# MoE down-projection weight sums fed from PSUM copies, weight differences shared between the Pool and Vector engines, and latent squares pre-added before the ones-matmul

A Trainium2 kernel in raw Bass, reviewed for correctness before it was run.

## The reference

~~~python
import jax, jax.numpy as jnp
from jax import lax
import numpy as np
D_MODEL = 1024
BATCH = 1
SEQ = 128
DEPTH = 2
DEC_BATCH = 1
DEC_SEQ = 128
PAST_LEN = 128
GRID_W = 64
N_HEADS = 4
QK_NOPE = 128
QK_ROPE = 64
V_DIM = 128
Q_LORA = 384
KV_LORA = 256
POOL_W = 512
POOL_GROUPS = 4
POOL_WINDOWS = (2, 4, 8, 16)
POOL_CH = POOL_W // POOL_GROUPS
D_MIX = N_HEADS * V_DIM + POOL_W
D_IN = Q_LORA + KV_LORA + QK_ROPE + POOL_W
D_FF = 2816
N_EXPERTS = 8
TOP_K = 2
D_FF_EXPERT = 3584
N_DENSE = (DEPTH + 1) // 2
N_MOE = DEPTH // 2
ROPE_BASE = 10000.0
EPS = 1e-6
Q_BLOCK = 128
kernel_name = "hymba_mla_pool_prefix_dit_step"
def rmsnorm(x, g):
    xf = x.astype(jnp.float32)
    y = xf * lax.rsqrt(jnp.mean(xf * xf, axis=-1, keepdims=True) + EPS)
    return (y * g.astype(jnp.float32)).astype(x.dtype)
def ada_params(cond, w_ada, b_ada):
    m = jax.nn.silu(cond) @ w_ada + b_ada
    return jnp.split(m[..., None, :], 6, axis=-1)
def modulate(h, shift, scale):
    return h * (1.0 + scale) + shift
def rope_2d_tables(n_tok):
    t = jnp.arange(n_tok)
    rows = (t // GRID_W).astype(jnp.float32)
    cols = (t % GRID_W).astype(jnp.float32)
    half = QK_ROPE // 2
    freqs = ROPE_BASE ** (-jnp.arange(0, half, 2, dtype=jnp.float32) / half)
    ang_r = rows[:, None] * freqs
    ang_c = cols[:, None] * freqs
    ang = jnp.concatenate([ang_r, ang_r, ang_c, ang_c], axis=-1)
    return jnp.cos(ang), jnp.sin(ang)
def rotate_half_axial(x):
    xr = x.reshape(x.shape[:-1] + (2, 2, QK_ROPE // 4))
    return jnp.concatenate([-xr[..., 1:, :], xr[..., :1, :]], axis=-2).reshape(x.shape)
def apply_rope(x, cos, sin):
    xf = x.astype(jnp.float32)
    return (xf * cos + rotate_half_axial(xf) * sin).astype(x.dtype)
def mixer_inputs(h, w_in, q_norm_g, kv_norm_g, w_uq):
    b, s, _ = h.shape
    proj = h @ w_in
    cq, ckv_raw, kpe, u = jnp.split(proj, [Q_LORA, Q_LORA + KV_LORA, Q_LORA + KV_LORA + QK_ROPE], axis=-1)
    q = (rmsnorm(cq, q_norm_g) @ w_uq).reshape(b, s, N_HEADS, QK_NOPE + QK_ROPE)
    ckv = rmsnorm(ckv_raw, kv_norm_g)
    return q[..., :QK_NOPE], q[..., QK_NOPE:], ckv, kpe, u
def expand_kv(ckv, w_ukv):
    b, s, _ = ckv.shape
    kv = (ckv @ w_ukv).reshape(b, s, N_HEADS, QK_NOPE + V_DIM)
    return kv[..., :QK_NOPE], kv[..., QK_NOPE:]
def mla_attend(q_nope, q_pe, k_nope, k_pe, v):
    b, sq = q_nope.shape[:2]
    nb = sq // Q_BLOCK
    scale = (QK_NOPE + QK_ROPE) ** -0.5
    def block(qs):
        qn, qp = qs
        s = (jnp.einsum('bqhd,bkhd->bhqk', qn, k_nope, preferred_element_type=jnp.float32)
             + jnp.einsum('bqhr,bkr->bhqk', qp, k_pe, preferred_element_type=jnp.float32))
        p = jax.nn.softmax(s * scale, axis=-1).astype(v.dtype)
        return jnp.einsum('bhqk,bkhd->bqhd', p, v)
    def to_blocks(t):
        return t.reshape((b, nb, Q_BLOCK) + t.shape[2:]).swapaxes(0, 1)
    o = lax.map(block, (to_blocks(q_nope), to_blocks(q_pe)))
    return o.swapaxes(0, 1).reshape(b, sq, N_HEADS * V_DIM)
def multiscale_pool(u):
    b, s, _ = u.shape
    ug = u.reshape(b, s, POOL_GROUPS, POOL_CH).astype(jnp.float32)
    cs = jnp.concatenate([jnp.zeros((b, 1, POOL_GROUPS, POOL_CH), jnp.float32), jnp.cumsum(ug, axis=1)], axis=1)
    t = jnp.arange(s)
    outs = []
    for g, w in enumerate(POOL_WINDOWS):
        lo = jnp.maximum(t - w // 2, 0)
        hi = jnp.minimum(t + w // 2, s)
        cnt = (hi - lo).astype(jnp.float32)[None, :, None]
        outs.append((cs[:, hi, g] - cs[:, lo, g]) / cnt - ug[:, :, g])
    return jnp.stack(outs, axis=2).astype(u.dtype)
def mixer_output(attn, u, w_pool, pool_scale, w_out):
    b, s = attn.shape[:2]
    pooled = jnp.einsum('bsgc,gcd->bsgd', multiscale_pool(u), w_pool).reshape(b, s, POOL_W) * pool_scale
    return jnp.concatenate([attn, pooled], axis=-1) @ w_out
def swiglu(h, w_gate, w_up, w_down):
    return (jax.nn.silu(h @ w_gate) * (h @ w_up)) @ w_down
def moe_swiglu(h, w_router, we_gate, we_up, we_down):
    b, s, d = h.shape
    x = h.reshape(b * s, d)
    logits = (x @ w_router).astype(jnp.float32)
    top_v, top_i = lax.top_k(logits, TOP_K)
    top_w = jax.nn.softmax(top_v, axis=-1)
    gates = jnp.sum(jax.nn.one_hot(top_i, N_EXPERTS, dtype=jnp.float32) * top_w[..., None], axis=1).astype(h.dtype)
    y = jnp.zeros_like(x)
    for e in range(N_EXPERTS):
        y = y + gates[:, e:e + 1] * swiglu(x, we_gate[e], we_up[e], we_down[e])
    return y.reshape(b, s, d)
def channel_mixer(l, h, ffn_w_gate, ffn_w_up, ffn_w_down, moe_w_router, moe_w_gate, moe_w_up, moe_w_down):
    j = l // 2
    if l % 2 == 0:
        return swiglu(h, ffn_w_gate[j], ffn_w_up[j], ffn_w_down[j])
    return moe_swiglu(h, moe_w_router[j], moe_w_gate[j], moe_w_up[j], moe_w_down[j])
def setup_inputs(seed: int = 0) -> dict:
    key = jax.random.key(seed)
    ks = iter(jax.random.split(key, 32))
    f32 = jnp.float32
    def nrm(shape, fan_in, mult=1.0):
        return jax.random.normal(next(ks), shape, f32) * (mult * fan_in ** -0.5)
    def gain(shape):
        return 1.0 + 0.02 * jax.random.normal(next(ks), shape, f32)
    return {
        "x_prompt": jax.random.normal(next(ks), (BATCH, SEQ, D_MODEL), f32),
        "x_sample": jax.random.normal(next(ks), (DEC_BATCH, DEC_SEQ, D_MODEL), f32),
        "c": jax.random.normal(next(ks), (DEC_BATCH, D_MODEL), f32),
        "cache_ckv": jax.random.normal(next(ks), (DEC_BATCH, DEPTH, PAST_LEN, KV_LORA), f32),
        "cache_kpe": jax.random.normal(next(ks), (DEC_BATCH, DEPTH, PAST_LEN, QK_ROPE), f32),
        "c_ctx": jax.random.normal(next(ks), (D_MODEL,), f32),
        "norm1_g": gain((DEPTH, D_MODEL)),
        "norm2_g": gain((DEPTH, D_MODEL)),
        "w_ada": nrm((DEPTH, D_MODEL, 6 * D_MODEL), D_MODEL, 0.5),
        "b_ada": 0.02 * jax.random.normal(next(ks), (DEPTH, 6 * D_MODEL), f32),
        "w_in": nrm((DEPTH, D_MODEL, D_IN), D_MODEL),
        "q_norm_g": gain((DEPTH, Q_LORA)),
        "kv_norm_g": gain((DEPTH, KV_LORA)),
        "w_uq": nrm((DEPTH, Q_LORA, N_HEADS * (QK_NOPE + QK_ROPE)), Q_LORA),
        "w_ukv": nrm((DEPTH, KV_LORA, N_HEADS * (QK_NOPE + V_DIM)), KV_LORA),
        "w_pool": nrm((DEPTH, POOL_GROUPS, POOL_CH, POOL_CH), POOL_CH),
        "pool_scale": gain((DEPTH, POOL_W)),
        "w_out": nrm((DEPTH, D_MIX, D_MODEL), D_MIX),
        "ffn_w_gate": nrm((N_DENSE, D_MODEL, D_FF), D_MODEL),
        "ffn_w_up": nrm((N_DENSE, D_MODEL, D_FF), D_MODEL),
        "ffn_w_down": nrm((N_DENSE, D_FF, D_MODEL), D_FF),
        "moe_w_router": nrm((N_MOE, D_MODEL, N_EXPERTS), D_MODEL),
        "moe_w_gate": nrm((N_MOE, N_EXPERTS, D_MODEL, D_FF_EXPERT), D_MODEL),
        "moe_w_up": nrm((N_MOE, N_EXPERTS, D_MODEL, D_FF_EXPERT), D_MODEL),
        "moe_w_down": nrm((N_MOE, N_EXPERTS, D_FF_EXPERT, D_MODEL), D_FF_EXPERT),
        "final_norm_g": gain((D_MODEL,)),
    }
def reference(x_prompt, x_sample, c, cache_ckv, cache_kpe, c_ctx,
              norm1_g, norm2_g, w_ada, b_ada, w_in, q_norm_g, kv_norm_g, w_uq, w_ukv,
              w_pool, pool_scale, w_out, ffn_w_gate, ffn_w_up, ffn_w_down,
              moe_w_router, moe_w_gate, moe_w_up, moe_w_down, final_norm_g):
    n_lat = x_sample.shape[1]
    cos, sin = rope_2d_tables(n_lat)
    xc, xl = x_prompt, x_sample
    new_ckv, new_kpe = [], []
    for l in range(DEPTH):
        sh1, sc1, g1, sh2, sc2, g2 = ada_params(c_ctx, w_ada[l], b_ada[l])
        h = modulate(rmsnorm(xc, norm1_g[l]), sh1, sc1)
        q_nope, q_pe, ckv, kpe, u = mixer_inputs(h, w_in[l], q_norm_g[l], kv_norm_g[l], w_uq[l])
        k_nope, v = expand_kv(ckv, w_ukv[l])
        attn = mla_attend(q_nope, q_pe, k_nope, kpe, v)
        xc = xc + g1 * mixer_output(attn, u, w_pool[l], pool_scale[l], w_out[l])
        h = modulate(rmsnorm(xc, norm2_g[l]), sh2, sc2)
        xc = xc + g2 * channel_mixer(l, h, ffn_w_gate, ffn_w_up, ffn_w_down,
                                     moe_w_router, moe_w_gate, moe_w_up, moe_w_down)
        new_ckv.append(ckv)
        new_kpe.append(kpe)
        sh1, sc1, g1, sh2, sc2, g2 = ada_params(c, w_ada[l], b_ada[l])
        h = modulate(rmsnorm(xl, norm1_g[l]), sh1, sc1)
        q_nope, q_pe, ckv_lat, kpe_lat, u = mixer_inputs(h, w_in[l], q_norm_g[l], kv_norm_g[l], w_uq[l])
        q_pe = apply_rope(q_pe, cos[:, None, :], sin[:, None, :])
        kpe_lat = apply_rope(kpe_lat, cos, sin)
        ckv_all = jnp.concatenate([ckv_lat, cache_ckv[:, l].astype(ckv_lat.dtype)], axis=1)
        kpe_all = jnp.concatenate([kpe_lat, cache_kpe[:, l].astype(kpe_lat.dtype)], axis=1)
        k_nope, v = expand_kv(ckv_all, w_ukv[l])
        attn = mla_attend(q_nope, q_pe, k_nope, kpe_all, v)
        xl = xl + g1 * mixer_output(attn, u, w_pool[l], pool_scale[l], w_out[l])
        h = modulate(rmsnorm(xl, norm2_g[l]), sh2, sc2)
        xl = xl + g2 * channel_mixer(l, h, ffn_w_gate, ffn_w_up, ffn_w_down,
                                     moe_w_router, moe_w_gate, moe_w_up, moe_w_down)
    y_prompt = rmsnorm(xc, final_norm_g)
    y_sample = rmsnorm(xl, final_norm_g)
    new_ckv_arr = jnp.stack(new_ckv, axis=1)
    new_kpe_arr = jnp.stack(new_kpe, axis=1)
    return (y_prompt, y_sample, new_ckv_arr, new_kpe_arr)
_drawn_inputs = setup_inputs
def setup_inputs(seed=0):
    import zlib
    import numpy as np
    out = dict(_drawn_inputs(seed))
    spreads = {}
    factors = {'cache_kpe': 3.466,
     'norm1_g': 2.874,
     'norm2_g': 3.145,
     'q_norm_g': 7.433,
     'kv_norm_g': 2.89,
     'pool_scale': 5.742,
     'final_norm_g': 2.796}
    for name, (base, spread) in spreads.items():
        noise = np.random.default_rng([zlib.crc32(name.encode()), seed]).standard_normal(out[name].shape)
        drawn = base * np.exp(spread * noise) if base else spread * noise
        out[name] = __import__('jax').numpy.asarray(drawn.astype(out[name].dtype))
    for name, factor in factors.items():
        out[name] = (out[name] * factor).astype(out[name].dtype)
    return out
~~~

## The kernel before

This version passed the check below.

Parts that the change does not touch are left out, as marked.

~~~python
import itertools
import numpy as np
import concourse.bass as bass
from concourse import mybir
from contextlib import ExitStack
D = 1024
T = 128
DEPTH = 2
PAST = 128
GRID_W = 64
NH = 4
NOPE = 128
ROPE = 64
VD = 128
QL = 384
KL = 256
POOL_WINDOWS = (2, 4, 8, 16)
NG = len(POOL_WINDOWS)
POOL_W = 512
FF = 2816
NE = 8
FE = 3584
EPS = 1e-6
ROPE_BASE = 10000.0
KD = D // 128
KQ = QL // 128
KK = KL // 128
N2 = 2 * T
ADA = 6 * D
ADA_CHUNK = 512
ADA_COLS = 4 * ADA_CHUNK
ADA_GROUPS = ADA // ADA_COLS
ADA_ITEMS = KD * ADA_GROUPS
FC = 256
FSTEPS = FF // FC
SLOTS = 7
SLOT = 2048
PIECE = 1024
PIECES = 7
CAP = 96
ROUNDS = -(-N2 // CAP)
E_WIDTH = (512, 384)
E_COL = (0, 2048)
NSTEP = len(E_WIDTH)
SG = CAP // 32
assert sum(4 * w for w in E_WIDTH) == FE
GATE_BANKS, UP_BANKS = (0, 1, 2), (3, 4, 5)
DOWN = ((0, 0, 0, 6, 0), (0, 1, 0, 6, 1), (0, 2, 0, 6, 2), (0, 2, 1, 6, 3),
        (1, 0, 0, 6, 0), (1, 1, 0, 6, 1), (1, 2, 0, 6, 2), (1, 2, 1, 6, 3),
        (0, 0, 1, 7, 0), (0, 1, 1, 7, 1), (1, 0, 1, 7, 2), (1, 1, 1, 7, 3))
G_ORDER = ((0, 1, 2), (2, 0, 1))
DOWN_PLACE = {"m1": (5, 2), "m2": (6, 0), "m3": (7, 0), "m4": (6, 1), "m5": (7, 1), "m6": (7, 3), "m7": (5, 3),
              "h0a": (5, 0), "h0b": (6, 3), "h0c": (6, 2), "h1a": (5, 1), "h1b": (7, 2)}
DOWN_TURNS = (("m2", "m5", "m1", "m6", "m3", "m4", "h0c", "m7", "h0a", "h1a", "h1b"),
              ("h0b", "m2", "m5", "m1", "m6", "m3", "m4", "h1b", "m7", "h0a", "h1a"),
              ("m1", "h0b", "m2", "m5", "h1b", "m6", "m3", "m4", "h1b", "m7", "h0a"),
              ("m5", "m1", "m6", "m2", "m4", "h0c", "m7", "m3", "h1a", "h1b", "h0b"))
BLOCKS = sum(E_WIDTH) // 64
DOWN_ORDER = [(n, x, name) for n in range(BLOCKS) for x, name in enumerate(DOWN_TURNS[n % 4])]
DOWN_BEGINS = {next((n, x) for n, x, b in DOWN_ORDER if b == a) for a in DOWN_PLACE}
DOWN_ENDS = {max((n, x) for n, x, b in DOWN_ORDER if b == a) for a in DOWN_PLACE}
W_SUMS = 3
W_PLACES = 4
H_BLOCKS = 8
ROWS_BANK_FIRST = 5
GATHER_BANK = 0
FIRST_BANK = 6
TOGETHER = 4
GROUPS = {0: (1, 2, 3), 3: (4, 5, 6, 7)}
def gathers_before(e, rnd):
    if rnd:
        return 1 + 2 * len(GROUPS) + NE * (rnd - 1) + e + 1
    return 1 + 2 * sum(e >= group[0] for group in GROUPS.values())
COMBINE = ((0, 0, 6), (1, 0, 7), (0, 1, 6), (1, 1, 7))
COMBINE_END = ((0, 0, 0), (1, 0, 1), (0, 1, 2), (1, 1, 3))
PLACES_BANKS = (6, 7)
ROWS_KEPT = CAP * (NE - 1)
def combines_before(k):
    return k - (NE - 1)
X_BANK = {(0, 0): 4, (1, 0): 7, (0, 1): 1, (1, 1): 2}
GATE_BANK = {(0, 0): 3, (0, 1): 5, (1, 0): 6, (1, 1): 0}
SUMS = (0, 3, 5, 5, 7)
PAD = 8
TP = T + 2 * PAD
C_ID, C_ROT, C_COS, C_SIN, C_TRI, C_IOTA, C_CNT = (128 * i for i in range(7))
C_COLS = C_CNT + NG * 128
V_BADA, V_N1, V_N2 = 0, 96, 112
V_FIN, V_PS, V_QG, V_KG, V_CC, V_C = (128 + i for i in (0, 8, 16, 22, 26, 34))
V_B_ROWS = 42
def constants():
# ... lines 91 to 105 left out
    out[:, C_COS:C_COS + 128] = np.tile(np.cos(ang), (2, 1))
    out[:, C_SIN:C_SIN + 128] = np.tile(np.sin(ang), (2, 1))
# ... lines 108 to 113 left out
DIRECT = ("cache", "uq", "ukv", "pool", "ada")
IN_COLS = ((0, 256), (256, 512), (512, QL + KL + ROPE), (704, 960), (960, 1216))
HALF_COLS = ((0, 512), (512, QL + KL + ROPE), (704, 1216))
HK = KD // 2
HALF_PIECE = (0, 0, 1, 1, 2, 3, 4, 4, 5, 5)
HALF_OFFSET = (0, 128, 0, 128, 0, 0, 0, 128, 0, 128)
HALF_PIECES = 6
IN_LAST, IN_LATENTS = (5, 4), (4, 2)
FIRST_ITEMS = KD // 2
ADA_PLACES = {
# ... lines 124 to 126 left out
ADA_BEGIN = dict(zip(ADA_PLACES, itertools.accumulate(ADA_PLACES.values(), initial=0)))
assert sum(ADA_PLACES.values()) == DEPTH * ADA_ITEMS
ROWS_BANK = 6
TURNED_BANK = (7, 7, 7, 7, 7, 5)
SCORES_BANK = (4, 5, 2, 3)
POOL_BANK = (0, 1)
HEADS_BANK = (5, 4)
OUT_BANK = (7, 1, 0, 3)
TURNED_P = (0, 4, 2, 3)
SPLIT_AHEAD = (2, 4)
# ... lines 137 to 160 left out
STREAM = stream()
ITEM = {x: n for n, x in enumerate(STREAM)}
# ... lines 163 to 166 left out
def first(kind, l, j):
    return PIECE0[ITEM[kind, l, j]]
def end(kind, l, j):
    return PIECE0[ITEM[kind, l, j] + 1]
def within(kind, l, j):
    return PIECE0[min(ITEM[kind, l, j] + SLOTS + 1, N0)]
TRANSFERS = {"cache": 3}
_count = [0] * SLOTS
ARRIVED = []
# ... lines 176 to 178 left out
DIRECT_USED = {("cache", 0): 1, ("uq", 0): 2, ("uq", 1): 2, ("pool", 0): 3, ("ukv", 0): 4}
# ... lines 180 to 182 left out
EXPERT = expert_items()
E_ITEM = {x: i for i, x in enumerate(EXPERT)}
E_ITEMS = len(EXPERT)
ESLOTS = 14
RING = ESLOTS * SLOT
E_SIZE = [SLOT if what == "d" else 4 * E_WIDTH[s] for what, s, _ in EXPERT]
E_BEGIN = [sum(E_SIZE[:i]) for i in range(E_ITEMS)]
E_TURNS = sum(E_SIZE) // RING
assert sum(E_SIZE) == E_TURNS * RING
assert all(a // RING == (a + n - 1) // RING for a, n in zip(E_BEGIN, E_SIZE))
E_PLACE = [a % RING for a in E_BEGIN]
E_FIRST = sum(a < RING for a in E_BEGIN)
assert E_BEGIN[:E_FIRST] == [SLOT * i for i in range(E_FIRST)]
E_SECOND = [i for i in range(1, E_ITEMS) if E_PLACE[i - 1] // SLOT == E_PLACE[i] // SLOT]
def arrival(i):
    return ESLOTS + E_SECOND.index(i) if i in E_SECOND else E_PLACE[i] // SLOT
E_SEM = [arrival(i) for i in range(E_ITEMS)]
SEMS = max(E_SEM) + 1
# ... lines 201 to 204 left out
E_ARRIVED = [16 * sum(E_SEM[x] == E_SEM[i] for x in range(i + 1)) for i in range(E_ITEMS)]
E_PER_SEM = [16 * E_SEM.count(x) for x in range(SEMS)]
MOE_ARRIVED = _count + [0] * (SEMS - SLOTS)
def program(nc, ins, consts, y_prompt, y_sample, new_ckv, new_kpe, y_rows):
# ... lines 209 to 212 left out
    ALU = mybir.AluOpType
    ACT = mybir.ActivationFunctionType
    AX = mybir.AxisListType
    SCALE = float(NOPE + ROPE) ** -0.5
    ctx = ExitStack()
    with ctx:
# ... lines 219 to 223 left out
        def sem(name):
            return ctx.enter_context(nc.semaphore(name))
# ... lines 226 to 301 left out
        P = P1[:, :, :, :].bitcast(f32)
        token_rows_at = place_at[0]
        PT = sb("PT", 128, NE, 2, 128, dt=f32r)
# ... lines 305 to 332 left out
        h_s4 = (hm[:, :, 384:384 + 16 * n0].rearrange("p a (j t) -> p a j t", t=32), sg[:, :, 384:384 + 32 * n1 // SG].rearrange("p a (j t) -> p a j t", t=32))
        def quarters(n):
            w = ering[:, E_PLACE[E_ITEM["d", 0, 0] + n]:E_PLACE[E_ITEM["d", 0, 0] + n] + SLOT].rearrange("p (r n) -> p r n", r=2)
            return w[:, 0, 0:512], w[:, 0, 512:1024], w[:, 1, 0:512], w[:, 1, 512:1024]
        def arrived_quarters(eng, k, n):
            i = E_ITEM["d", 0, 0] + n
            eng.wait_ge(in_slot[E_SEM[i]], k * E_PER_SEM[E_SEM[i]] + (MOE_ARRIVED[E_SEM[i]] + E_ARRIVED[i]))
# ... lines 340 to 342 left out
        ps = ctx.enter_context(nc.psum_tensor("ps", [128, 8, 512], f32))
# ... lines 344 to 348 left out
        vecT_done, vecT_ready, ident_in = sem("vecT_done"), sem("vecT_ready"), sem("ident_in")
        xT_done, x_ready = sem("xT_done"), sem("x_ready")
        silu_ready, ada_used = sem("silu_ready"), sem("ada_used")
        mrow_ready, modT_done, mod_ready, amod_ready = (sem(x) for x in ("mrow_ready", "modT_done", "mod_ready", "amod_ready"))
        sums_ready, pool_sums_ready = sem("sums_ready"), sem("pool_sums_ready")
        sq_ready, ss_done, rt_ready, rs_ready, rs_done = (sem(x) for x in ("sq_ready", "ss_done", "rt_ready", "rs_ready", "rs_done"))
        rqk_ready, rqk_done = sem("rqk_ready"), sem("rqk_done")
        normed, h_ready, h_last_ready = sem("normed"), sem("h_ready"), sem("h_last_ready")
        hxh_ready, hx_ready = sem("hxh_ready"), sem("hx_ready")
        rows_first_ready, mod_first_turned, mod_first_ready, amod_first_ready = (sem(x) for x in ("rows_first_ready", "mod_first_turned", "mod_first_ready", "amod_first_ready"))
        hxh_first_ready, hx_begun = sem("hxh_first_ready"), sem("hx_begun")
        cacheT_ready, kv_done = sem("cacheT_ready"), sem("kv_done")
        u_ready, sqqk_ready, ssqk_done, kpe_rot_done = (sem(x) for x in ("u_ready", "sqqk_ready", "ssqk_done", "kpe_rot_done"))
        rtqk_ready, qkvn_ready, kpe_ready = (sem(x) for x in ("rtqk_ready", "qkvn_ready", "kpe_ready"))
        qraw_ready, qpe_rot_done, qpe_ready = (sem(x) for x in ("qraw_ready", "qpe_rot_done", "qpe_ready"))
        k_ready, v_ready, s_done, nmx_ready, p_ready, pn_ready = (sem(x) for x in ("k_ready", "v_ready", "s_done", "nmx_ready", "p_ready", "pn_ready"))
        pT_done, pT_low_ready, pT_high_ready, o_done, oh_ready, ol_ready = (sem(x) for x in ("pT_done", "pT_low_ready", "pT_high_ready", "o_done", "oh_ready", "ol_ready"))
        pool_ready, pooledh_ready, pooledl_ready = (sem(x) for x in ("pool_ready", "pooledh_ready", "pooledl_ready"))
        kv_outT_done, kv_out_ready, stored = (sem(x) for x in ("kv_outT_done", "kv_out_ready", "stored"))
        fsg_ready, fh_ready, fxh_ready, fx_ready, ffn_done = (sem(x) for x in ("fsg_ready", "fh_ready", "fxh_ready", "fx_ready", "ffn_done"))
        h2T_done, h2_ready, logits_done, sel_ready, rank_done = (sem(x) for x in ("h2T_done", "h2_ready", "logits_done", "sel_ready", "rank_done"))
        e1_ready, top2_ready = sem("e1_ready"), sem("top2_ready")
        h2h_ready, h2l_ready = sem("h2h_ready"), sem("h2l_ready")
        P_ready, PT_done, PT_first_ready, PT_last_ready = (sem(x) for x in ("P_ready", "PT_done", "PT_first_ready", "PT_last_ready"))
        now_ready = sem("now_ready")
        xt_done, xt_first_ready, xt_last_ready = sem("xt_done"), sem("xt_first_ready"), sem("xt_last_ready")
        gate_done, gate_first_ready, gate_last_ready = sem("gate_done"), sem("gate_first_ready"), sem("gate_last_ready")
        over_ready, shift_ready = sem("over_ready"), sem("shift_ready")
        eg_done, eu_done, esg_ready, eh_ready, eT_ready = (sem(x) for x in ("eg_done", "eu_done", "esg_ready", "eh_ready", "eT_ready"))
        Y_even_ready, Y_ready, Yh_ready, Yl_ready = sem("Y_even_ready"), sem("Y_ready"), sem("Yh_ready"), sem("Yl_ready")
        cmb_done, gated_ready = sem("cmb_done"), sem("gated_ready")
        Y_first_end, Y_last_end, Y_added_end = (sem(x) for x in ("Y_first_end", "Y_last_end", "Y_added_end"))
        Y_row_even, Y_row_ready, Y_row_stored = sem("Y_row_even"), sem("Y_row_ready"), sem("Y_row_stored")
        h_sums_ready = sem("h_sums_ready")
        wsum_ready, wsum_used, wdif_ready = (sem(x) for x in ("wsum_ready", "wsum_used", "wdif_ready"))
        rows_in = [sem(f"rows_in{b}") for b in range(2)]
        rows_weighed, rows_added = sem("rows_weighed"), sem("rows_added")
        cmb_end = sem("cmb_end")
        yss_ready, yrt_ready, yrs_ready, y_ready = sem("yss_ready"), sem("yrt_ready"), sem("yrs_ready"), sem("y_ready")
        gat_half = sem("gat_half")
        gat_done, xg_first_ready, xg_last_ready = sem("gat_done"), sem("xg_first_ready"), sem("xg_last_ready")
        dve_step, act_step, pool_step = sem("dve_step"), sem("act_step"), sem("pool_step")
        ident = cst[:, C_ID:C_ID + 128]
        class Steps:
            def __init__(self, eng, semaphore):
                self.eng, self.sem, self.n = eng, semaphore, 0
            def __call__(self, instruction):
# ... lines 396 to 438 left out
        def _(sp):
# ... lines 440 to 449 left out
            for n, (kind, l, j) in enumerate(STREAM):
# ... lines 451 to 466 left out
                elif kind == "ukv":
                    sp.dma_start(slot(n, KK, NH * (NOPE + VD)), w["ukv"][l]).then_inc(s, 16)
                elif kind == "ada" and l == 0 and j < KD:
                    half, k = divmod(j, FIRST_ITEMS)
# ... lines 471 to 498 left out
            def together(i):
                n = 3 if i + 2 == E_ITEM["d", 0, 0] else 2 if EXPERT[i][0] == "g" else 1
                return list(range(i, i + n))
            def load_all(e, begin, end, used):
                i = begin
                while i < end:
                    items = together(i)
                    sp.wait_ge(pieces_used, used + (MP0 + max(before_in_place(x) for x in items)))
                    for x in items:
                        load(e, x)
# ... lines 509 to 519 left out
            for i in range(E_FIRST):
# ... lines 521 to 525 left out
                else:
                    sp.wait_ge(pieces_used, MP0)
                load(0, i)
            experts(0)
# ... lines 530 to 542 left out
        def _(pool):
            step = Steps(pool, pool_step)
            nc.gpsimd.memset(silu_c[:, :, :], 0.0).then_inc(cleared, 1)
            nc.gpsimd.memset(eps[:, :], EPS)
            nc.gpsimd.memset(ones[:, :], 1.0).then_inc(cleared, 1)
            pool.wait_ge(xT_done, 1)
            nc.gpsimd.memset(up, 0.0).then_inc(cleared, 1)
# ... lines 550 to 552 left out
            for l in range(DEPTH):
                pool.wait_ge(u_ready, l + 1)
                src = up
                for g, w in enumerate(POOL_WINDOWS):
# ... lines 557 to 567 left out
                    if g == NG - 1:
                        last.then_inc(pool_ready, 1)
                    else:
                        step(last)
                    src = dst
                if l == 0:
                    for r in (1, 2):
                        pool.wait_ge(sq_ready, 4 * 2 + r + 1)
                        if r > 1:
                            pool.wait_ge(pool_sums_ready, r - 1)
                        nc.gpsimd.tensor_tensor(sq[:, 0:2, :], sq[:, 0:2, :], sq[:, 2 * r:2 * r + 2, :], ALU.add).then_inc(pool_sums_ready, 1)
            pool.wait_ge(h2_ready, 4)
            for k in range(NE - 1):
                pool.wait_ge(Y_row_ready, 1 + 2 * k)
                for n in range(BLOCKS):
                    t = BLOCKS * k + n
                    arrived_quarters(pool, k, n)
                    if n >= 2:
                        pool.wait_ge(pieces_used, k * E_ITEMS + (MP0 + E_ITEM["d", 0, 0] + n - 1))
                    b11, b12, b21, b22 = quarters(n)
                    nc.gpsimd.tensor_tensor(wdif[:, t % 2, :], b22, b12, ALU.subtract).then_inc(wdif_ready, 1)
            pool.wait_ge(Y_row_stored, 16 * NE)
            for j in range(2):
                for b in range(2):
                    if j:
# ... lines 593 to 596 left out
        def _(act):
            step = Steps(act, act_step)
            A = nc.scalar.activation
# ... lines 600 to 605 left out
            split = [0]
            def upto(q_end):
                for q in range(split[0], min(q_end, MP0)):
                    n = next(n for n in range(N0) if PIECE0[n + 1] > q)
# ... lines 610 to 612 left out
                    if q >= PIECES:
                        act.wait_ge(pieces_used, q - PIECES + 1)
                    raw = raw_piece(n, half)
                    A(next(halves(q, raw)), raw, ACT.Copy).then_inc(high_ready, 1)
                    split[0] = q + 1
            AHEAD = PIECES - 1
# ... lines 619 to 673 left out
            def mixer(l):
# ... lines 675 to 678 left out
                upto(end("in", l, IN_LAST[l]))
                act.wait_ge(pieces_used, end("in", l, IN_LATENTS[l]))
                A(cqT[:, 0:2, :], ps[:, 1, :], ACT.Copy)
                A(cqT[:, 2, :], ps[:, 2, 0:N2], ACT.Copy)
# ... lines 683 to 744 left out
            for c in range(FSTEPS):
                upto(min(end("gate", 0, c) + AHEAD, within("gate", 0, c)))
                act.wait_ge(pieces_used, end("gate", 0, c))
                if c >= 2:
                    act.wait_ge(fh_ready, c - 1)
# ... lines 750 to 754 left out
                if c >= 2:
                    act.wait_ge(pieces_used, end("down", 0, c - 2))
                A(fx[:, c % 2, :, 0, :], fh[:, c % 2, :].rearrange("p (k t) -> p k t", t=N2), ACT.Copy).then_inc(fxh_ready, 1)
            mixer(1)
# ... lines 759 to 781 left out
                    for m in range(4):
                        last = A(xg[:, 4 * turn + m, group[0] % TOGETHER:group[-1] % TOGETHER + 1, :],
                                 ps[:, GATHER_BANK + m, 0:len(group) * CAP].rearrange("p (e t) -> p e t", t=CAP), ACT.Copy)
                        if m % 2:
                            last.then_inc((xg_first_ready, xg_last_ready)[m // 2], 1)
            def take_Y_row(k):
                A(Yt[:, :], ps[:, ROWS_BANK_FIRST, :], ACT.Copy).then_inc(Y_row_even, 1)
                act.wait_ge(Y_row_even, 2 * k - 1)
                A(Y_a[0:32, :], Yt[64:96, :], ACT.Copy)
                A(Y_b[64:96, :], Yt[32:64, :], ACT.Copy).then_inc(Y_row_even, 1)
                act.wait_ge(Y_row_ready, 1 + 2 * k)
                act.dma_start(y_rows[CAP * (k - 1):CAP * k, :], Y_row[0:CAP, :]).then_inc(Y_row_stored, 16)
            def take_Y(n):
                A(Yh[0:CAP, 0:512], ps[0:CAP, 6, :], ACT.Copy).then_inc(Yh_ready, 1)
                A(Yt[0:64, :], ps[0:64, 7, :], ACT.Copy).then_inc(Y_even_ready, 1)
                A(Yh[64:CAP, 512:1024], ps[96:128, 6, :], ACT.Copy).then_inc(Yh_ready, 1)
                act.wait_ge(Y_ready, n)
                A(Yh[0:64, 512:1024], Yt[0:64, :], ACT.Copy).then_inc(Yh_ready, 1)
            def experts(rnd):
                if rnd:
                    act.wait_ge(pieces_used, NE * rnd * E_ITEMS + MP0)
                    take_Y(combines_before(NE * rnd))
                take_xg(gathers_before(0, rnd), GATHER_BANK if rnd else FIRST_BANK)
                if rnd == 0:
                    act.wait_ge(h2_ready, 4)
# ... lines 807 to 809 left out
                    act.dma_start(y_rows[ROWS_KEPT:ROWS_KEPT + 1, :], Y_row[0:1, :]).then_inc(Y_row_stored, 16)
                def expert(e, begins=False, ends=False):
                    k = e + NE * rnd
                    if not begins:
                        act.wait_ge(pieces_used, k * E_ITEMS + MP0)
                        if rnd:
                            take_Y(combines_before(k))
                        else:
                            take_Y_row(k)
                    for turn in range(2) if begins and rnd else ():
                        act.wait_ge(PT_done, 2 * rnd + turn)
                        A(PT[0:CAP, 4 * turn:4 * turn + 2, :, :], ps[0:CAP, PLACES_BANKS[0], :].rearrange("p (e b t) -> p e b t", e=2, b=2), ACT.Copy).then_inc(PT_first_ready, 1)
                    for s, width in enumerate(E_WIDTH):
                        for j, g in enumerate(G_ORDER[s]):
                            act.wait_ge(eg_done, (k * NSTEP + s) * SG + (j + 1))
                            A(sg[:, g, 0:width], ps[:, GATE_BANKS[g], 0:width], ACT.Silu).then_inc(esg_ready, 1)
                    if rnd:
                        if not ends:
                            take_xg(gathers_before(e + 1, rnd))
                    elif e in GROUPS:
                        take_group(GROUPS[e])
                expert(0, begins=True)
                if rnd == 0:
                    for e in range(1, NE - 1):
                        expert(e)
                else:
                    with act.Fori(1, NE - 1) as e:
                        expert(e)
                expert(NE - 1, ends=True)
            experts(0)
            act.wait_ge(over_ready, 1)
            more = act.value_load(over[0:1, 0:1])
            with act.If(more > 0):
                for rnd in range(1, ROUNDS):
                    experts(rnd)
                act.wait_ge(pieces_used, NE * ROUNDS * E_ITEMS + MP0)
            A(stat[:, 30:31], eps[:, 0:1], ACT.Sqrt)
            act.wait_ge(pieces_used, NE * E_ITEMS + MP0)
            A(Yt[0:64, :], ps[0:64, 7, :], ACT.Copy).then_inc(Y_row_even, 1)
            A(Y_whole[64:CAP, 512:1024], ps[96:128, 6, :], ACT.Copy).then_inc(Y_last_end, 1)
# ... lines 850 to 863 left out
        def _(dve):
            step = Steps(dve, dve_step)
            V = nc.vector
            split = [0]
            AHEAD = PIECES - 1
            def upto(q_end):
                for q in range(split[0], min(q_end, MP0)):
                    n = next(n for n in range(N0) if PIECE0[n + 1] > q)
                    raw = raw_piece(n, q - PIECE0[n])
                    hi, lo = halves(q, raw)
                    dve.wait_ge(high_ready, q + 1)
                    V.tensor_tensor(lo, raw, hi, ALU.subtract).then_inc(low_ready, 1)
                    split[0] = q + 1
            dve.wait_ge(xT_done, 1)
# ... lines 878 to 906 left out
            def norm_b(t, halves_too=True):
# ... lines 908 to 913 left out
                if halves_too:
                    dve.wait_ge(h_ready, t + 1)
                    step(V.tensor_copy(hx[:, 0:4, 0, :], hT[:, 0:4, :]))
                    for q in range(2):
                        if q:
                            dve.wait_ge(hxh_ready, t + 1)
                        x = slice(4 * q, 4 * q + 4)
                        V.tensor_tensor(hx[:, x, 1, :], hT[:, x, :], hx[:, x, 0, :], ALU.subtract).then_inc(hx_ready, 1)
            def take_mod(m):
                l, j = divmod(m, ADA_GROUPS)
# ... lines 924 to 950 left out
            def norm_b_first(half):
# ... lines 952 to 962 left out
                step(V.tensor_copy(hx[:, x, 0, :], hT[:, x, :]))
                V.tensor_tensor(hx[:, x, 1, :], hT[:, x, :], hx[:, x, 0, :], ALU.subtract).then_inc(hx_begun, 1)
            def lows_of_last(half):
                x = slice(4 * half + 2, 4 * half + 4)
                dve.wait_ge((hxh_first_ready, hxh_ready)[half], 1)
                V.tensor_tensor(hx[:, x, 1, :], hT[:, x, :], hx[:, x, 0, :], ALU.subtract).then_inc(hx_ready, 1)
            def take_cache(l):
                dve.wait_ge(direct_used, 4 * l + DIRECT_USED["cache", 0])
                if l:
                    dve.wait_ge(pieces_used, end("down", 0, FSTEPS - 1))
                V.tensor_copy(ckvT[:, :, 2 * T:], ps[:, 3, 0:2 * PAST].rearrange("p (k t) -> p k t", k=KK))
                V.tensor_copy(kpeT[:, 2 * T:], ps[:, 3, 2 * PAST:3 * PAST]).then_inc(cacheT_ready, 1)
# ... lines 975 to 993 left out
                    last = V.scalar_tensor_tensor(x, src(k, b), mod[:, l, 24 * i + 16 + k, b:b + 1], x, ALU.mult, ALU.add)
                if k % 2:
                    last.then_inc(x_ready, 1)
                if k == KD - 1:
                    dve.wait_ge(x_ready, 4 * (2 * l + i + 2))
            def mixer(l):
                if l:
                    upto(min(first("in", l, 0) + AHEAD, within("down", 0, FSTEPS - 1)))
                    take_amod(l, 0)
                    norm_a(2 * l)
                    norm_b(2 * l)
                    take_cache(l)
                upto(min(end("in", l, IN_LAST[l]) + AHEAD, within("in", l, IN_LAST[l])))
                dve.wait_ge(pieces_used, end("in", l, IN_LAST[l]))
                dve.wait_ge(cleared, 3)
                if l:
                    dve.wait_ge(pool_ready, l)
                for i in range(2):
                    last = V.tensor_copy(up[:, 2 * i:2 * i + 2, :, PAD:PAD + T], ps[:, 4 + i, :].rearrange("p (g b t) -> p g b t", g=2, b=2))
                last.then_inc(u_ready, 1)
                dve.wait_ge(rtqk_ready, l + 1)
                V.reciprocal(rtqk[:, :], rtqk[:, :]).then_inc(rqk_ready, 1)
                dve.wait_ge(consts_in, 16)
                dve.wait_ge(kpe_rot_done, l + 1)
                V.tensor_copy(kpeT[:, 0:T], kpe_raw[:, 0:T])
                V.tensor_tensor(kpeT[:, T:2 * T], kpe_raw[:, T:2 * T], cst[:, C_COS:C_COS + T], ALU.mult)
# ... lines 1020 to 1068 left out
                for i in range(2):
                    dve.wait_ge(oh_ready, 2 * l + i + 1)
                    V.tensor_tensor(hx[:, 2 * i:2 * i + 2, 1, :], ps[:, HEADS_BANK[i], :].rearrange("p (h t) -> p h t", h=2), hx[:, 2 * i:2 * i + 2, 0, :], ALU.subtract).then_inc(ol_ready, 1)
                for j in range(4):
                    upto(min(end("out", l, j) + AHEAD, within("out", l, j)))
                    if j > 1:
                        add_squares(2 * l + 1, (j - 1,))
                    dve.wait_ge(pieces_used, end("out", l, j))
                    for m in (2 * j, 2 * j + 1):
                        residual(l, 0, m, lambda k, b: ps[:, OUT_BANK[k // 2], (k % 2) * N2 + b * T:(k % 2) * N2 + (b + 1) * T])
# ... lines 1079 to 1082 left out
            for c in range(FSTEPS):
                if c == 0:
                    upto(end("up", 0, c))
                upto(min(end("up", 0, c) + AHEAD, within("up", 0, c)))
                dve.wait_ge(pieces_used, end("up", 0, c))
                dve.wait_ge(fsg_ready, c + 1)
                V.tensor_tensor(fh[:, c % 2, :], fsg[:, c % 2, :], ps[:, 1, :], ALU.mult).then_inc(fh_ready, 1)
                dve.wait_ge(fxh_ready, c + 1)
                dve.wait_ge(fh_ready, c + 1)
                V.tensor_tensor(fx[:, c % 2, :, 1, :], fh[:, c % 2, :].rearrange("p (k t) -> p k t", t=N2), fx[:, c % 2, :, 0, :], ALU.subtract).then_inc(fx_ready, 1)
                if c == 1:
                    take_mod(3)
# ... lines 1095 to 1097 left out
            for k in range(KD):
                if k % 2 == 0 and k < KD - 2:
                    dve.wait_ge(ffn_done, k // 2 + 1)
                elif k == KD - 2:
                    dve.wait_ge(pieces_used, end("down", 0, FSTEPS - 1))
                residual(0, 1, k, lambda k, b: ps[:, 2 + k // 2, (k % 2) * N2 + b * T:(k % 2) * N2 + (b + 1) * T])
            mixer(1)
# ... lines 1105 to 1175 left out
            def take_Y_row(k):
                dve.wait_ge(pieces_used, k * E_ITEMS + MP0)
                dve.wait_ge(Y_row_even, 2 * k - 1)
                u2 = Y_b[96:128, :]
# ... lines 1180 to 1187 left out
                V.tensor_tensor(Y_row[0:CAP, 512:1024], ps[0:CAP, 7, :], Y_b[0:CAP, :], ALU.add).then_inc(Y_row_ready, 1)
            def sum_weights(k, n, j):
                at = W_SUMS * (BLOCKS * k + n) + j
                b11, b12, b21, b22 = quarters(n)
                before = wsum[:, (at - 1) % W_PLACES, :]
                if j == 0:
                    arrived_quarters(dve, k, n)
                else:
                    dve.wait_ge(wsum_ready, at)
                if at >= W_PLACES:
                    dve.wait_ge(wsum_used, at - W_PLACES + 1)
                x, y = ((b12, b11), (b22, before), (b21, before))[j]
                V.tensor_tensor(wsum[:, at % W_PLACES, :], x, y, ALU.subtract).then_inc(wsum_ready, 1)
            def sum_hidden(s, j):
                a11, a12, a21, a22 = (hidden(s, g, odd) for g in range(2) for odd in range(2))
                if j == 0:
                    V.tensor_tensor(h_s3[s], a11, a21, ALU.subtract)
                elif j == 1:
                    step(V.tensor_tensor(a21, a21, a22, ALU.add))
                elif j == 2:
                    step(V.tensor_tensor(h_s2[s], a21, a11, ALU.subtract))
                else:
                    split = dict(a=(2, SG)[s])
                    parts = (x.rearrange("p (a j) t -> p a j t", **split) for x in (a12, h_s2[s]))
                    V.tensor_tensor(h_s4[s], *parts, ALU.subtract).then_inc(h_sums_ready, 1)
            def add_rows():
                for j in range(2):
# ... lines 1215 to 1223 left out
            def add_Y(e, n, copied=True):
# ... lines 1225 to 1227 left out
                dve.wait_ge(Yh_ready, 3 * n - 2)
                V.tensor_tensor(Yl[0:CAP, 0:512], ps[0:CAP, 6, :], Yh[0:CAP, 0:512], ALU.subtract).then_inc(Yl_ready, 1)
                dve.wait_ge(Y_even_ready, n)
                V.tensor_tensor(Yt[0:64, :], ps[64:128, 7, :], Yt[0:64, :], ALU.add).then_inc(Y_ready, 1)
# ... lines 1232 to 1234 left out
                dve.wait_ge(Yh_ready, 3 * n)
                V.tensor_tensor(Yl[0:64, 512:1024], Yt[0:64, :], Yh[0:64, 512:1024], ALU.subtract).then_inc(Yl_ready, 1)
            def weigh(e, n, r, combined=cmb_done, weighted=gated_ready, places=COMBINE):
                b, half, bank = places[r]
# ... lines 1239 to 1253 left out
            def experts(rnd):
# ... lines 1255 to 1261 left out
                if rnd == 0:
                    for b in range(2):
                        dve.wait_ge(h2h_ready, b + 1)
                        V.tensor_tensor(h2l[:, b, :], h2[:, b, :], h2h[:, b, :], ALU.subtract).then_inc(h2l_ready, 1)
                    find_rows()
                    weigh_tokens()
                    dve.wait_ge(stored, 32 * DEPTH)
                def expert(e, begins=False, ends=False):
                    k = e + NE * rnd
                    if begins and not rnd:
# ... lines 1272 to 1284 left out
                    for s, width in enumerate(E_WIDTH):
                        for j, g in enumerate(G_ORDER[s]):
                            n = (k * NSTEP + s) * SG
                            dve.wait_ge(esg_ready, n + (j + 2))
                            if j < SG - 1:
                                dve.wait_ge(eu_done, (k * NSTEP + s) * (SG - 1) + (j + 1))
                            else:
                                dve.wait_ge(pieces_used, k * E_ITEMS + (MP0 + E_ITEM["u", s, KD - 1] + 1))
                            turn = SG * s + j
                            if turn >= 2 or not begins or rnd:
                                dve.wait_ge(eT_ready, k * NSTEP * SG + (turn - 1))
                            V.tensor_tensor(hm[:, turn % 2, 0:width], sg[:, g, 0:width], ps[:, UP_BANKS[g], 0:width], ALU.mult).then_inc(eh_ready, 1)
                            dve.wait_ge(eh_ready, n + (j + 1))
                            V.transpose(eT[s][:, g, :, :].rearrange("p (n o) t -> p n o t", o=2),
                                        hm[:, turn % 2, 0:width].rearrange("p (n r o) -> p n o r", r=32, o=2)).then_inc(eT_ready, 1)
# ... lines 1300 to 1362 left out
        def _(pe):
# ... lines 1364 to 1453 left out
            def project(out, q, order, waits=None):
                hi, lo = piece(q, KD)
                for n, k in enumerate(order):
# ... lines 1457 to 1461 left out
                    last = mm(out, lo[:, k, :], xh, start=False, stop=n == KD - 1)
                last.then_inc(pieces_used, 1)
            def project_out(l, m, pooled):
                hi, lo = piece(first("out", l, m // 2) + m % 2, KD)
# ... lines 1466 to 1473 left out
                if not pooled:
                    last.then_inc(pieces_used, 1)
            def half_bank(bank, half):
                return ps[:, bank, half * N2:(half + 1) * N2]
            def project_half(half, i, bank, side):
# ... lines 1479 to 1494 left out
                if i == 9 or HALF_PIECE[i + 1] != HALF_PIECE[i]:
                    last.then_inc(pieces_used, 1)
            def direct(out, ws, x):
                for k, w in enumerate(ws):
                    last = mm(out, w, x[:, k, :], start=k == 0, stop=k == len(ws) - 1)
                return last
            def mixer(l):
# ... lines 1502 to 1521 left out
                                pe.wait_ge(cacheT_ready, 1)
                            project_half(half, i, bank, side)
                            if half == 0:
                                if 2 <= i < 2 + FIRST_ITEMS:
                                    first_mod_rows(range(FIRST_ITEMS + i - 2, FIRST_ITEMS + i - 1))
                                if i == 6:
                                    turn_first(1)
                else:
                    for i, (bank, side) in enumerate(blocks):
                        if i == 3:
                            pe.wait_ge(cacheT_ready, l + 1)
                        project(half_bank(bank, side), first("in", l, 0) + i, range(KD), (4 * l + 1) if i == 0 else None)
                pe.wait_ge(sqqk_ready, l + 1)
                for m in range(KQ + KK):
                    for b in range(2):
                        a = 2 * (m >= KQ) + b
                        last = mm(ps[:, 1, a:a + 1], sqqk[:, m, b * T:(b + 1) * T], ones[:, 0:1], start=m == 0 and b == 0, stop=m in (KQ - 1, KQ + KK - 1), skip_group_check=True)
                last.then_inc(ssqk_done, 1)
                pe.wait_ge(consts_in, 16)
                rot = cst[:, C_ROT:C_ROT + 128]
                mm(ps[:, 2, 0:T], rot, kpe_raw[:, T:], start=True, stop=True).then_inc(kpe_rot_done, 1)
                beside = items_at("latents", l)
                mod_rows(beside[:len(beside) - 4])
                pe.wait_ge(rqk_ready, l + 1)
                for a in range(4):
                    last = mm(ps[:, 3, a * 128:(a + 1) * 128], rtqk[:, a:a + 1].to_broadcast([128, 128]), ident, start=True, stop=True)
                last.then_inc(rqk_done, 1)
                mod_rows(beside[-4:-2])
                pe.wait_ge(qkvn_ready, l + 1)
                pe.wait_ge(u_ready, l + 1)
                w0 = slot(arrived("uq", l, 0), 2, NH * (NOPE + ROPE))
                w1 = slot(arrived("uq", l, 1), 1, NH * (NOPE + ROPE))
# ... lines 1554 to 1918 left out
OVER_LIMIT = float(CAP)
_INS = ["x_prompt", "x_sample", "c", "cache_ckv", "cache_kpe", "c_ctx", "norm1_g", "norm2_g", "w_ada", "b_ada", "w_in",
        "q_norm_g", "kv_norm_g", "w_uq", "w_ukv", "w_pool", "pool_scale", "w_out", "ffn_w_gate", "ffn_w_up", "ffn_w_down",
        "moe_w_router", "moe_w_gate", "moe_w_up", "moe_w_down", "final_norm_g"]
_OUTS = [(1, T, D), (1, T, D), (1, DEPTH, T, KL), (1, DEPTH, T, ROPE)]
def kernel(**inputs):
# ... lines 1925 to 1929 left out
    for name in _INS:
        a = np.ascontiguousarray(inputs[name])
        arrays[f"in_{name}"] = a
        aps[name] = nc.dram_tensor(f"in_{name}", a.shape, f32, kind="ExternalInput").ap()
    arrays["in_constants"] = constants()
    consts = nc.dram_tensor("in_constants", (128, C_COLS), f32, kind="ExternalInput").ap()
    outs = [nc.dram_tensor(f"out_{i}", s, f32, kind="ExternalOutput").ap() for i, s in enumerate(_OUTS)]
    y_rows = nc.dram_tensor("y_rows", (ROWS_KEPT + 1, D), f32, kind="Internal").ap()
# ... lines 1938 to 1941 left out
~~~

## The change

The change speeds up the Strassen-style down projection of round 0. In experts 1, 2, 4, 5 and 6 the Scalar engine copies one operand of each later weight sum into an idle PSUM bank, so the Vector engine reads one operand from PSUM and only one from SBUF. In experts 0 and 3, where those banks take the gathers, the Vector engine forms `wdif` itself and the Pool engine skips them. In the mixer, the Vector engine first adds the q and kv squares into two blocks, so the tensor engine needs four ones-matmuls instead of ten.

~~~diff
--- before.py
+++ after.py
@@ -60,14 +60,17 @@
 DOWN_BEGINS = {next((n, x) for n, x, b in DOWN_ORDER if b == a) for a in DOWN_PLACE}
 DOWN_ENDS = {max((n, x) for n, x, b in DOWN_ORDER if b == a) for a in DOWN_PLACE}
 W_SUMS = 3
 W_PLACES = 4
-H_BLOCKS = 8
+COPY_BANKS = (0, 1, 3, 2)
+COPY_FIRST = W_PLACES
+COPIES = W_SUMS * BLOCKS - COPY_FIRST
 ROWS_BANK_FIRST = 5
 GATHER_BANK = 0
 FIRST_BANK = 6
 TOGETHER = 4
 GROUPS = {0: (1, 2, 3), 3: (4, 5, 6, 7)}
+COPIED = [e for e in range(NE - 1) if e not in GROUPS]
 def gathers_before(e, rnd):
     if rnd:
         return 1 + 2 * len(GROUPS) + NE * (rnd - 1) + e + 1
     return 1 + 2 * sum(e >= group[0] for group in GROUPS.values())
@@ -357,9 +360,9 @@
         hxh_ready, hx_ready = sem("hxh_ready"), sem("hx_ready")
         rows_first_ready, mod_first_turned, mod_first_ready, amod_first_ready = (sem(x) for x in ("rows_first_ready", "mod_first_turned", "mod_first_ready", "amod_first_ready"))
         hxh_first_ready, hx_begun = sem("hxh_first_ready"), sem("hx_begun")
         cacheT_ready, kv_done = sem("cacheT_ready"), sem("kv_done")
-        u_ready, sqqk_ready, ssqk_done, kpe_rot_done = (sem(x) for x in ("u_ready", "sqqk_ready", "ssqk_done", "kpe_rot_done"))
+        u_ready, sqqk_ready, sqqk_added, ssqk_done, kpe_rot_done = (sem(x) for x in ("u_ready", "sqqk_ready", "sqqk_added", "ssqk_done", "kpe_rot_done"))
         rtqk_ready, qkvn_ready, kpe_ready = (sem(x) for x in ("rtqk_ready", "qkvn_ready", "kpe_ready"))
         qraw_ready, qpe_rot_done, qpe_ready = (sem(x) for x in ("qraw_ready", "qpe_rot_done", "qpe_ready"))
         k_ready, v_ready, s_done, nmx_ready, p_ready, pn_ready = (sem(x) for x in ("k_ready", "v_ready", "s_done", "nmx_ready", "p_ready", "pn_ready"))
         pT_done, pT_low_ready, pT_high_ready, o_done, oh_ready, ol_ready = (sem(x) for x in ("pT_done", "pT_low_ready", "pT_high_ready", "o_done", "oh_ready", "ol_ready"))
@@ -379,9 +382,9 @@
         cmb_done, gated_ready = sem("cmb_done"), sem("gated_ready")
         Y_first_end, Y_last_end, Y_added_end = (sem(x) for x in ("Y_first_end", "Y_last_end", "Y_added_end"))
         Y_row_even, Y_row_ready, Y_row_stored = sem("Y_row_even"), sem("Y_row_ready"), sem("Y_row_stored")
         h_sums_ready = sem("h_sums_ready")
-        wsum_ready, wsum_used, wdif_ready = (sem(x) for x in ("wsum_ready", "wsum_used", "wdif_ready"))
+        wsum_ready, wsum_used, wdif_ready, wcopy_ready = (sem(x) for x in ("wsum_ready", "wsum_used", "wdif_ready", "wcopy_ready"))
         rows_in = [sem(f"rows_in{b}") for b in range(2)]
         rows_weighed, rows_added = sem("rows_weighed"), sem("rows_added")
         cmb_end = sem("cmb_end")
         yss_ready, yrt_ready, yrs_ready, y_ready = sem("yss_ready"), sem("yrt_ready"), sem("yrs_ready"), sem("y_ready")
@@ -576,9 +579,9 @@
                         if r > 1:
                             pool.wait_ge(pool_sums_ready, r - 1)
                         nc.gpsimd.tensor_tensor(sq[:, 0:2, :], sq[:, 0:2, :], sq[:, 2 * r:2 * r + 2, :], ALU.add).then_inc(pool_sums_ready, 1)
             pool.wait_ge(h2_ready, 4)
-            for k in range(NE - 1):
+            for k in COPIED:
                 pool.wait_ge(Y_row_ready, 1 + 2 * k)
                 for n in range(BLOCKS):
                     t = BLOCKS * k + n
                     arrived_quarters(pool, k, n)
@@ -790,8 +793,20 @@
                 A(Y_a[0:32, :], Yt[64:96, :], ACT.Copy)
                 A(Y_b[64:96, :], Yt[32:64, :], ACT.Copy).then_inc(Y_row_even, 1)
                 act.wait_ge(Y_row_ready, 1 + 2 * k)
                 act.dma_start(y_rows[CAP * (k - 1):CAP * k, :], Y_row[0:CAP, :]).then_inc(Y_row_stored, 16)
+            def copy_quarters(k):
+                for at in range(COPY_FIRST, W_SUMS * BLOCKS):
+                    n, j = divmod(at, W_SUMS)
+                    if j == 0 or at == COPY_FIRST:
+                        arrived_quarters(act, k, n)
+                    if at >= COPY_FIRST + len(COPY_BANKS):
+                        act.wait_ge(wsum_ready, W_SUMS * BLOCKS * k + at - len(COPY_BANKS) + 1)
+                    bank = COPY_BANKS[at % len(COPY_BANKS)]
+                    if bank == UP_BANKS[0]:
+                        act.wait_ge(eh_ready, k * NSTEP * SG + SG + 2)
+                    b11, b12, b21, b22 = quarters(n)
+                    A(ps[:, bank, :], (b12, b22, b21)[j], ACT.Copy).then_inc(wcopy_ready, 1)
             def take_Y(n):
                 A(Yh[0:CAP, 0:512], ps[0:CAP, 6, :], ACT.Copy).then_inc(Yh_ready, 1)
                 A(Yt[0:64, :], ps[0:64, 7, :], ACT.Copy).then_inc(Y_even_ready, 1)
                 A(Yh[64:CAP, 512:1024], ps[96:128, 6, :], ACT.Copy).then_inc(Yh_ready, 1)
@@ -827,8 +842,10 @@
                         if not ends:
                             take_xg(gathers_before(e + 1, rnd))
                     elif e in GROUPS:
                         take_group(GROUPS[e])
+                    elif not ends:
+                        copy_quarters(k)
                 expert(0, begins=True)
                 if rnd == 0:
                     for e in range(1, NE - 1):
                         expert(e)
@@ -1002,8 +1019,13 @@
                     take_amod(l, 0)
                     norm_a(2 * l)
                     norm_b(2 * l)
                     take_cache(l)
+                upto(end("in", l, IN_LAST[l]))
+                dve.wait_ge(sqqk_ready, l + 1)
+                V.tensor_tensor(sqqk[:, 2:4, :], sqqk[:, 2:4, :], sqqk[:, 1:5:3, :], ALU.add).then_inc(sqqk_added, 1)
+                dve.wait_ge(sqqk_added, 2 * l + 1)
+                V.tensor_tensor(sqqk[:, 2, :], sqqk[:, 2, :], sqqk[:, 0, :], ALU.add).then_inc(sqqk_added, 1)
                 upto(min(end("in", l, IN_LAST[l]) + AHEAD, within("in", l, IN_LAST[l])))
                 dve.wait_ge(pieces_used, end("in", l, IN_LAST[l]))
                 dve.wait_ge(cleared, 3)
                 if l:
@@ -1196,9 +1218,17 @@
                     dve.wait_ge(wsum_ready, at)
                 if at >= W_PLACES:
                     dve.wait_ge(wsum_used, at - W_PLACES + 1)
                 x, y = ((b12, b11), (b22, before), (b21, before))[j]
+                own = at - W_SUMS * BLOCKS * k
+                if k in COPIED and own >= COPY_FIRST:
+                    dve.wait_ge(wcopy_ready, COPIES * COPIED.index(k) + own - COPY_FIRST + 1)
+                    x = ps[:, COPY_BANKS[own % len(COPY_BANKS)], :]
                 V.tensor_tensor(wsum[:, at % W_PLACES, :], x, y, ALU.subtract).then_inc(wsum_ready, 1)
+                if j == 0 and k not in COPIED:
+                    if n >= 2:
+                        dve.wait_ge(pieces_used, k * E_ITEMS + (MP0 + E_ITEM["d", 0, 0] + n - 1))
+                    V.tensor_tensor(wdif[:, (BLOCKS * k + n) % 2, :], b22, b12, ALU.subtract).then_inc(wdif_ready, 1)
             def sum_hidden(s, j):
                 a11, a12, a21, a22 = (hidden(s, g, odd) for g in range(2) for odd in range(2))
                 if j == 0:
                     V.tensor_tensor(h_s3[s], a11, a21, ALU.subtract)
@@ -1530,13 +1560,13 @@
                     for i, (bank, side) in enumerate(blocks):
                         if i == 3:
                             pe.wait_ge(cacheT_ready, l + 1)
                         project(half_bank(bank, side), first("in", l, 0) + i, range(KD), (4 * l + 1) if i == 0 else None)
-                pe.wait_ge(sqqk_ready, l + 1)
-                for m in range(KQ + KK):
+                pe.wait_ge(sqqk_added, 2 * l + 2)
+                for i in range(2):
                     for b in range(2):
-                        a = 2 * (m >= KQ) + b
-                        last = mm(ps[:, 1, a:a + 1], sqqk[:, m, b * T:(b + 1) * T], ones[:, 0:1], start=m == 0 and b == 0, stop=m in (KQ - 1, KQ + KK - 1), skip_group_check=True)
+                        a = 2 * i + b
+                        last = mm(ps[:, 1, a:a + 1], sqqk[:, KQ - 1 + i, b * T:(b + 1) * T], ones[:, 0:1], start=a == 0, stop=True, skip_group_check=True)
                 last.then_inc(ssqk_done, 1)
                 pe.wait_ge(consts_in, 16)
                 rot = cst[:, C_ROT:C_ROT + 128]
                 mm(ps[:, 2, 0:T], rot, kpe_raw[:, T:], start=True, stop=True).then_inc(kpe_rot_done, 1)
~~~

## The check

The check is the build for the chip, then a run in the instruction-level simulator with its race detector on. The run must end, and the outputs must be finite and agree with the reference within bounds. The ways it can end:

A. it passes
B. a data race: two accesses to the same memory (SBUF, PSUM or DRAM) that nothing orders, a PSUM bank conflict among them
C. a semaphore race: a wait that different increments can meet, or an increment or clear that is not ordered with a wait and can change what the wait sees
D. deadlock or hang: instructions wait on each other for ever, whether the build finds the cycle, the simulator stops, or the run times out
E. NaN or inf turns up in an output or on the way
F. wrong values: finite, but they differ from the reference by more than the check allows
G. a read of memory that was never written or still holds another tile's data, or an access out of bounds
H. the build refuses the kernel: no space, an operand or instruction that the hardware rules do not allow, or a check of the builder such as low-precision accumulation
I. the chip stops the program with an error

## The review, before the run

**PSUM banks 0, 1, 3, 2 as copy buffers.** `COPIED` is [1, 2, 4, 5, 6], and `copy_quarters` runs `at` from 4 to 41.
- First use of banks 0–2: the Scalar engine's own Silu reads of step 1 come earlier in its order. Each waited on `eg_done`, so the gate matmuls have ended.
- First use of bank 3 (`UP_BANKS[0]`): `G_ORDER[1]` is (2, 0, 1), so the product reading bank 3 is the second of step 1. `eh_ready` is then 6k+3+2, exactly `k * NSTEP * SG + SG + 2`.
- Reuse: copy `at` takes the bank of `at-4` and waits for `wsum_ready` ≥ 42k+at-3. That is the completion of the sum that read it.
- Hand-back: block 13's third sum must be consumed by a down matmul, so PE waits for `wsum_ready` 42(k+1) before the next expert's gates. That covers every Vector read and, through `wcopy_ready`, every copy.
- `DOWN_PLACE` uses only banks 5–7. Gathers into banks 0–3 belong to experts 0 and 3, which are excluded.
- The Trainium skill's PSUM page says Scalar or Vector writes leave the written bits alone. The next gate group therefore behaves as before, provided it starts with a clearing matmul.

**`wcopy_ready`.** There are 38 increments per copied expert. The wait is 38·index+own-3: 1 for the first copy, 38 for own = 41. Both sides choose the bank by the expert-local index, and `(b12, b22, b21)[j]` matches the replaced `x`. The Vector instruction has one PSUM input, within the limit on the PSUM page.

**Ring data.** The Scalar engine calls `arrived_quarters` at `at` = 4 and at each j = 0. A slot is reloaded only after `pieces_used`. That follows PE's use of the sum, the Vector read and the copy, so the new reader is covered.

**`wdif_ready` with two incrementing engines.** This deserves the least trust.
- Expert 0's 14 increments come from Vector. Pool starts expert 1 after `Y_row_ready` ≥ 3, which follows `take_Y_row(1)` and its `pieces_used` wait for all of expert 0.
- Vector begins expert 3 after `take_Y_row(3)`, hence after PE consumed all of Pool's expert 2. Pool's expert 4 waits for `Y_row_ready` ≥ 9.
- No increments of the two engines overlap, so each PE wait has one possible source. The same chain protects the two `wdif` places; n ≥ 2 waits for block n-2.
- This assumes `sum_weights` follows `take_Y_row` within an expert, in part of the file not shown.

**Deadlock.**
- Sums 0–3 need no copy. Sum 4 already needed `wsum_used` from the down phase, so it cannot precede the step-1 gates. Among the weight sums, copy `at` depends at most on sum `at-4`; it also waits for its quarters' DMA and, for bank 3, for `eh_ready`.
- Vector's new wait at block n needs block n-2, whose sums and difference were issued earlier. Its hidden sums were already needed before that block's last weight sum could be used.
- In the mixer, Vector now waits for `sqqk_ready` after `upto(end("in", l, IN_LAST[l]))`. It has then supplied every low half the projections need, and the Scalar engine does the same `upto` before the latents.

**`sqqk`.**
- `1:5:3` is blocks 1 and 4, so block 2 gets q1 and block 3 gets kv1; block 0 is then added to 2. `sqqk_added` rises by 2 per layer; the waits 2l+1 and 2l+2 match.
- PE reads blocks 2 and 3 into columns 0–3 in the old order. Only a = 0 starts, so columns 1–3 overwrite cleared bits.
- Layer 1's rewrite is ordered through `ssqk_done`, which the Scalar engine must have for `rtqk`. Earlier facts PE drew from `sqqk_ready` arrive transitively.

**Shapes and numerics.** Quarters and banks are both 128×512. The fp32 copy does not alter the operand; the squares only change summation order.

**Build.** `H_BLOCKS` is deleted; no visible line uses it, but hidden lines cannot be checked. Two more semaphores should fit. A stepped slice is ordinary indexing.

Chances: A 87%, B 4%, C 2%, D 3%, E 0.5%, F 1%, G 0.5%, H 2%, I 0%.

Forecast: A

## The result

The version failed with a data race.

~~~text
RaceCondition: Single-core race (core 0)
WRITE(ps) without proper synchronization with prior op READ(ps) which is Activation instruction #309, but this WRITE is only synchronized with Activation instructions through #307.
Prior Instruction I-2286 : ACT Activation wait:S[eg_done]>=11 out=[dt.float32@sg_92_set:[[1536, 128], [1, 384]]] in=[dt.float32@ps_set:[[4096, 128], [1, 384]], 0, 1, 0] func=ActivationFunctionType.Silu  update:S[esg_ready]++1
Current Instruction I-2290 : ACT Activation wait:S[in_slot1]>=384 out=[dt.float32@ps_set:[[4096, 128], [1, 512]]] in=[dt.float32@ering_52_set+3584:[[28672, 128], [1, 512]], 0, 1, 0] func=ActivationFunctionType.Copy  update:S[wcopy_ready]++1
~~~

## The repair

A later version passed the same check. Against the failing version:

~~~diff
--- before.py
+++ after.py
@@ -789,18 +789,19 @@
                             last.then_inc((xg_first_ready, xg_last_ready)[m // 2], 1)
             def take_Y_row(k):
                 A(Yt[:, :], ps[:, ROWS_BANK_FIRST, :], ACT.Copy).then_inc(Y_row_even, 1)
                 act.wait_ge(Y_row_even, 2 * k - 1)
                 A(Y_a[0:32, :], Yt[64:96, :], ACT.Copy)
                 A(Y_b[64:96, :], Yt[32:64, :], ACT.Copy).then_inc(Y_row_even, 1)
                 act.wait_ge(Y_row_ready, 1 + 2 * k)
                 act.dma_start(y_rows[CAP * (k - 1):CAP * k, :], Y_row[0:CAP, :]).then_inc(Y_row_stored, 16)
             def copy_quarters(k):
+                act.wait_ge(esg_ready, k * NSTEP * SG + NSTEP * SG + 1)
                 for at in range(COPY_FIRST, W_SUMS * BLOCKS):
                     n, j = divmod(at, W_SUMS)
                     if j == 0 or at == COPY_FIRST:
                         arrived_quarters(act, k, n)
                     if at >= COPY_FIRST + len(COPY_BANKS):
                         act.wait_ge(wsum_ready, W_SUMS * BLOCKS * k + at - len(COPY_BANKS) + 1)
                     bank = COPY_BANKS[at % len(COPY_BANKS)]
                     if bank == UP_BANKS[0]:
                         act.wait_ge(eh_ready, k * NSTEP * SG + SG + 2)
~~~

## Why

**The fault.** `copy_quarters` makes the Scalar engine a writer of PSUM banks that the same engine has just read. No wait on the completion of those reads stands before the first two writes.

The tool's message fits expert 1, the first entry of `COPIED`.
- With k = 1, the Silus of step 1 wait for `(k * NSTEP + s) * SG + (j + 1)`, which is 10, 11 and 12.
- The prior instruction waits for `eg_done` ≥ 11, so it is s = 1, j = 1. `G_ORDER[1]` is (2, 0, 1), so it reads bank 0 with width 384. The printed operand agrees: `ps` with no offset, 384 columns.
- One more Silu follows, j = 2, reading bank 1.
- `copy_quarters(1)` then starts at `at` = 4. `divmod(4, 3)` gives n = 1, j = 1, so the operand is `b22` and the bank is `COPY_BANKS[0]`, which is 0.
- The current instruction writes all 512 columns of that bank. Its input offset 3584 is 2048 + 1536, the last quarter of a 2048-element slot.

The copy's only wait is `in_slot1` ≥ 384, from `arrived_quarters`. It reports that a DMA has landed and says nothing about a Silu. The `eg_done` waits show that PE finished writing before the Silu read. They do not show that the Silu has finished. Program order on the Scalar engine did not count as completion for the checker here, so the write races with the read.

**Which banks were exposed.** By reading, `at` = 5 has the same gap on bank 1, whose Silu directly precedes the copies. The report stopped before that.

From `at` = 6 the line `act.wait_ge(eh_ready, k * NSTEP * SG + SG + 2)` closes the rest. It requires Vector's product for j = 1, which itself waited for `esg_ready` ≥ 6k+6. That covers bank 3 and also the bank-2 Silu (j = 0) before `at` = 7 writes bank 2. Later copies wait for `wsum_ready`, the completion of the Vector sum that read the bank.

**The repair.** One line does the work: `act.wait_ge(esg_ready, k * NSTEP * SG + NSTEP * SG + 1)`, ahead of the loop. Each Silu increments `esg_ready` on completion, six per expert.

The extra 1 matches the existing Vector wait, `esg_ready` ≥ `n + (j + 2)`. For s = 1, j = 2 that is 6k+7, the same value. So the new wait, 13 for k = 1, holds the first copy until all six Silus of this expert have completed.

The wait follows those six Silus in Scalar's own order, so it depends on nothing later. It orders the actual read completions before the writes, so it is a cure and not a way to quiet the checker.

The repair changes nothing else. The copy banks, the `wcopy_ready` counts, the split of `wdif` between Pool and Vector, the pre-added squares and the removed `H_BLOCKS` all stand in the version that passed.

**Not settled.** The increment behind the offset of 1 in `esg_ready` is not in the printed lines; its presence follows from the existing Vector wait and from the repaired run ending. Why the checker's knowledge stops at #307 is not shown. One reading is that PE's step-1 gate matmuls waited for step 0's Silus, so `eg_done` carried only those completions back.

## On a chip

Nothing shown settles this. The Trainium skill's VectorE page measures stale same-engine read-after-write without a semaphore, a ScalarE accumulator used as the next scale included, but this is a write after a read, and the skill's PSUM page calls the ScalarE queue strict FIFO. Harm on the chip therefore looks unlikely but is unproven; what is certain is that the checker objects.

## The review in hindsight

The miss is in the first bullet: "the Scalar engine's own Silu reads of step 1 come earlier in its order. Each waited on `eg_done`, so the gate matmuls have ended." The right pair was picked, Silu read against copy write, and then closed with two arguments that do not order it. Coming earlier in one engine's order was taken as having completed. The `eg_done` wait orders PE's write before the read, which is a different pair.

The code showed the rule. In `take_Y_row`, directly above `copy_quarters`, the Scalar engine waits on its own increment with `act.wait_ge(Y_row_even, 2 * k - 1)`. Vector does so with `dve.wait_ge(eh_ready, n + (j + 1))`, and the change itself adds `dve.wait_ge(sqqk_added, 2 * l + 1)`. Those three guard a read after the engine's own write. `dve.wait_ge(eT_ready, k * NSTEP * SG + (turn - 1))` guards the pair missed here: it holds Vector's next write of `hm` until Vector's own transpose has read that place. Listing the waits between the last Silu and copy `at` = 4 leaves only a DMA semaphore.

Least trust went to `wdif_ready`, which stood unchanged in the passing version. The bank-3 and bank-reuse bullets were sound.

## What to carry to other kernels

When a change makes an engine write a buffer that it used only to read, look for a wait on the completion of its own last read. Program order on that engine did not satisfy the race detector in this run. A wait that the reader passed orders the producer before the read, not the read before the next write. For the first trips of a new loop, before its steady-state waits apply, list every wait ahead of each write and name the access it covers.
